# A change to a kernel

A Trainium2 kernel in raw Bass. Each change is traced through the code before it is run; then its result is given, and at the end why.

## The inputs

From the reference program:

~~~python
D_MODEL = 1024
BATCH = 1
SEQ = 256
DEPTH = 1
GRID_W = 64
CTX_LEN = 256
N_HEADS = 6
QK_NOPE_DIM = 128
QK_ROPE_DIM = 64
V_HEAD_DIM = 128
Q_LORA_RANK = 384
KV_LORA_RANK = 256
MLA_WIDTH = N_HEADS * V_HEAD_DIM
FOURIER_GROUPS = 4
FOURIER_GROUP_DIM = 64
FOURIER_WIDTH = FOURIER_GROUPS * FOURIER_GROUP_DIM
MIX_WIDTH = MLA_WIDTH + FOURIER_WIDTH
IN_PROJ_WIDTH = FOURIER_WIDTH + Q_LORA_RANK + KV_LORA_RANK + QK_ROPE_DIM
ROPE_BASE = 10000.0
Q_BLOCK = 128
N_EXPERTS = 32
TOP_K = 4
D_FF = 1024
SWIGLU_LIMIT = 7.0
SWIGLU_ALPHA = 1.702
EXPERT_BLOCK = 128
RMS_EPS = 1e-6
N_MOD = 6
DEPTH_2 = 2
HEAD_DIM = 64
MOBA_HEADS = D_MODEL // (2 * HEAD_DIM)
MOBA_BLOCK = 256
MOBA_TOPK = 3
NSA_HEADS = D_MODEL // (2 * HEAD_DIM)
NSA_KV_GROUPS = 2
NSA_HEADS_PER_GROUP = NSA_HEADS // NSA_KV_GROUPS
NSA_CMP_BLOCK = 32
NSA_CMP_STRIDE = 16
NSA_CMP_HIDDEN = 256
NSA_SLC_BLOCK = 64
NSA_TOPN = 16
NSA_WINDOW = 512
NSA_FORCE_SCORE = 1e6
FOX_HEADS = D_MODEL // HEAD_DIM
NEG_INF = -1e30
def setup_inputs(seed=0):
    out = dict(first_inputs(seed))
    for name, value in second_inputs(seed + 1).items():
        if name != "x":
            out[name + "_2"] = value
    return out
def setup_inputs(seed=0):
    import zlib
    import numpy as np
    out = dict(_drawn_inputs(seed))
    spreads = {}
    factors = {'norm_ffn_post': 3.228,
     'norm_q_lat': 7.241,
     'norm_kv_lat': 2.799,
     'b_router': 2.773,
     'b_gate': 8.0,
     'b_up': 8.0,
     'b_down': 8.0,
     'mix_norm_2': 5.627,
     'cmp_pos_k_2': 8.0,
     'final_norm_2': 2.869}
    for name, (base, spread) in spreads.items():
        noise = np.random.default_rng([zlib.crc32(name.encode()), seed]).standard_normal(out[name].shape)
        drawn = base * np.exp(spread * noise) if base else spread * noise
        out[name] = __import__('jax').numpy.asarray(drawn.astype(out[name].dtype))
    for name, factor in factors.items():
        out[name] = (out[name] * factor).astype(out[name].dtype)
    return out
~~~

## The kernel

This version passes the check below. Parts that the changes do not touch are left out, as marked.

~~~python
import math
from contextlib import ExitStack
import numpy as np
import concourse.bass as bass
import concourse.mybir as mybir
F32 = mybir.dt.float32
I32 = mybir.dt.int32
U32 = mybir.dt.uint32
ALU = mybir.AluOpType
ACT = mybir.ActivationFunctionType
AX = mybir.AxisListType.X
P = 128
D = 1024
C = D // P
SEQ = 256
# ... lines 16 to 26 left out
PASSES = EXPERTS + SPARE + 1
# ... lines 28 to 38 left out
EPS2 = 1e-5
# ... lines 40 to 61 left out
        at, n = CONST[name]
# ... lines 63 to 80 left out
    half = ROPE // 2
# ... lines 82 to 111 left out
def keep_busy(m, pe, bank, n, at=0):
# ... lines 113 to 118 left out
class Memory:
# ... lines 120 to 127 left out
    def sem(self, name):
        context = self.nc.semaphore(name)
        s = context.__enter__()
        self.of_stage.append((context, s))
        return s
# ... lines 133 to 139 left out
def cst(m, name, rows=P, lo=0, n=None):
    at, width = CONST[name]
    src = m.consts
    if at >= LASTING:
        src, at = m.early, at - LASTING
    return src[0:rows, at + lo:at + (width if n is None else lo + n)]
def col(m, name, i=0, n=1):
    at, _ = ROWS[name]
# ... lines 148 to 157 left out
def stage_first(nc, m, t):
# ... lines 159 to 180 left out
    index = s.sb("index", [P, QT, 8], U32)
    x, xT, hT, ps, ring = m.x, m.xT, m.hT, m.ps, m.ring
    low = ring[:, 24:36, :].rearrange("p a n -> p (a n)")
# ... lines 184 to 196 left out
    wide = early_tile(2 * D)
# ... lines 198 to 201 left out
    rows = uT.rearrange("p j n -> p (j n)")[:, 0:P]
# ... lines 203 to 208 left out
    probT = wide[:, D:2 * D].rearrange("p (k n) -> p k n", k=4)
# ... lines 210 to 220 left out
    acc = ring[:, 12:16, :].rearrange("p a n -> p (a n)")
    w_out = ring[:, 0:8, :]
    mix = ring[:, 16:18, :].rearrange("p a n -> p (a n)").rearrange("p (k n) -> p k n", k=4)
    sq = ring[:, 18, :].rearrange("p (k n) -> p k n", k=2)
# ... lines 225 to 231 left out
    SCALE = (NOPE + ROPE) ** -0.5
    BANKS = (6, 7, 0, 1)
    consts_in, late_in, rows_in, x_in, ctx_in, tab_in, up_in, wf_in, acc_in, wout_in, router_in = (
        m.sem(n) for n in ("consts_in", "late_in", "rows_in", "x_in", "ctx_in", "tab_in", "up_in", "wf_in", "acc_in", "wout_in",
                           "router_in"))
# ... lines 237 to 242 left out
        m.sem(n) for n in ("rows_t", "cols_ready", "ssum", "stds", "rstds", "normed", "x_ps", "copied_a", "copied_v", "silu_ready",
                           "silu_zero", "mods_ps", "mods_sb", "moda_ps"))
    modv_ready, gain_ready, h_a, h_v, line_ps, line_ready, proj_ps, proj_a, proj_v, var_ps, std_ok, rb_ok = (
        m.sem(n) for n in ("modv_ready", "gain_ready", "h_a", "h_v", "line_ps", "line_ready", "proj_ps", "proj_a", "proj_v", "var_ps",
                           "std_ok", "rb_ok"))
    rope_ps, rope_sb, rope_mul, rope_done, val_ps, val_sb, four_ps, four_sb, zeroed, modb_done = (
        m.sem(n) for n in ("rope_ps", "rope_sb", "rope_mul", "rope_done", "val_ps", "val_sb", "four_ps", "four_sb", "zeroed", "modb_done"))
    qk_ps, qk_sb, s_ps, s_max, s_neg, s_exp, s_inv, s_prob, pt_ps, pt_a, pt_v, pv_ps, pv_sb = (
        m.sem(n) for n in ("qk_ps", "qk_sb", "s_ps", "s_max", "s_neg", "s_exp", "s_inv", "s_prob", "pt_ps", "pt_a", "pt_v", "pv_ps",
                           "pv_sb"))
    msum_ps, msum_sb, modc_ps, modc_raw, modc_ok, crow_ps, sh_ps, sh_ok, mix_ps, mix_sb, mix_sq, mix_g, x1_mul, x1_ok, g2x_ok, x1_sq, x1_acc, lg_ps, part_ok, h2_ps, h2_ok = (
        m.sem(n) for n in ("msum_ps", "msum_sb", "modc_ps", "modc_raw", "modc_ok", "crow_ps", "sh_ps", "sh_ok", "mix_ps", "mix_sb", "mix_sq", "mix_g", "x1_mul",
                           "x1_ok", "g2x_ok", "x1_sq", "x1_acc", "lg_ps", "part_ok", "h2_ps", "h2_ok"))
# ... lines 256 to 260 left out
        at = r_at[0]
# ... lines 262 to 277 left out
    tmp = scratch((3, PASSES), EXPERTS)
# ... lines 279 to 282 left out
        m.sem(n) for n in ("logit_sb", "top8", "top_i", "top_f", "picked", "peak", "exped", "g_chain", "rank_ps", "key_ok", "more_chain",
                           "more_ps", "table_ok", "turned_ps", "turned_sb", "spread_ps", "spread_sb"))
    with nc.Block() as block:
# ... lines 286 to 345 left out
        def _(pe):
            ident, ones = cst(m, "ident"), cst(m, "ones")
# ... lines 348 to 648 left out
        def _(act):
# ... lines 650 to 731 left out
            def values(i, a):
                act.wait_ge(val_ps, i + 1)
                act.wait_ge(rb_ok, 3)
                act.activation(val[:, i, :], ps[:, a:a + 2, :].rearrange("p a n -> p (a n)")[:, 0:HEADS * VDIM], ACT.Copy,
                               scale=stats[:, 12 + i:13 + i]).then_inc(val_sb, 1)
# ... lines 737 to 744 left out
            def exp(h):
# ... lines 746 to 748 left out
                for i in range(QT):
                    act.activation(prob[:, h % 2, i, :], ps[:, 2 * (h % 2) + i, :], ACT.Exp, bias=top[:, 4 * h + i:4 * h + i + 1],
                                   scale=SCALE, accum_out=top[:, 4 * h + 2 + i:4 * h + 3 + i]).then_inc(s_exp, 1)
# ... lines 752 to 825 left out
        def _(v):
# ... lines 827 to 895 left out
            two = lambda a: a.rearrange("p (b n) -> p b n", b=1).to_broadcast([P, 2, SEQ])
# ... lines 897 to 982 left out
            def collect(k):
                v.wait_ge(x1_sq, k + 1)
                if k >= 2:
                    v.wait_ge(x1_acc, k - 1)
                v.tensor_tensor(acc1, acc1, sq[:, k % 2, :], ALU.add).then_inc(x1_acc, 1)
# ... lines 988 to 1084 left out
def stage_experts(nc, m, t):
    s = m.moe
    h2, ps = m.x, m.ps
# ... lines 1088 to 1103 left out
    def first_pass(eng, at, low=1):
        return eng.value_load(m.table[0:1, at], min_val=low, max_val=EXPERTS + SPARE)
    def last_before(eng, e):
        at = slice(PASSES + 1 + EXPERTS + e, PASSES + 2 + EXPERTS + e) if isinstance(e, int) else bass.ds(e + (PASSES + 1 + EXPERTS), 1)
# ... lines 1108 to 1112 left out
    with nc.Block() as block:
# ... lines 1114 to 1151 left out
        def _(pe):
# ... lines 1153 to 1163 left out
            def biases(parts):
                for half in range(2):
                    for part, bank in parts:
                        a = EXPERTS * part
                        mm = pe.matmul(ps[SLOTS * half:SLOTS * (half + 1), bank, :], now[a:a + EXPERTS, :],
                                       m.brows[a:a + EXPERTS, half * 512:(half + 1) * 512], start=True, stop=False,
                                       skip_group_check=True)
                mm.then_inc(bias_ps, 1)
            def arrived(v, turn, k):
                q, times = expert_part(v, k)
                pe.wait_ge(m.part_in[q], turn * 32 + 16 * times)
# ... lines 1175 to 1177 left out
            def expand(bank, part, v, turn):
                for c in range(C):
                    if c % 4 == 0:
                        arrived(v, turn, 2 * part + c // 4)
                    for half in range(2):
                        mm = pe.matmul(ps[SLOTS * half:SLOTS * (half + 1), bank, :], xs[:, c % 4, c // 4 * SLOTS:(c // 4 + 1) * SLOTS],
                                       weights(v, 8 * part + c)[:, half * 512:(half + 1) * 512], start=False, stop=(c == C - 1),
                                       skip_group_check=True)
                    if c % 4 == 3:
                        mm.then_inc(w_free, 1)
# ... lines 1188 to 1202 left out
            def one_pass(i, v, turn):
# ... lines 1204 to 1227 left out
                for f in range(C):
                    if f % 4 == 0:
                        arrived(v, turn, 4 + f // 4)
                    for half in range(2):
                        mm = pe.matmul(ps[SLOTS * half:SLOTS * (half + 1), Y, :], actT[:, f % 4, f // 4 * SLOTS:(f // 4 + 1) * SLOTS],
                                       weights(v, 16 + f)[:, half * 512:(half + 1) * 512], start=(f == 0), stop=(f == C - 1),
                                       skip_group_check=True)
# ... lines 1235 to 1241 left out
            with pe.Fori(0, EXPERTS // 3) as turn:
                for v in range(3):
                    first = first_pass(pe, bass.ds(turn * 3 + (PASSES + 1 + v), 1), v)
# ... lines 1245 to 1308 left out
class Attend:
    def __init__(self, m, banks, prob, probT, top):
        self.m, self.banks, self.prob, self.probT, self.top = m, banks, prob, probT, top
        self.s_ps, self.biased, self.peaked, self.neg, self.exped, self.inv, self.gated, self.ready, self.pt_ps, self.taken, self.pv_ps, self.stored = (
            m.sem(f"at_{n}") for n in ("s_ps", "biased", "peaked", "neg", "exped", "inv", "gated", "ready", "pt_ps", "taken",
                                           "pv_ps", "stored"))
    def raw(self, u, i):
        S = self.banks(u)[0]
# ... lines 1317 to 1319 left out
    def scores(self, pe, u, q, k, extra=None):
        S = self.banks(u)[0]
# ... lines 1322 to 1360 left out
    def turn(self, pe, u):
        ident, T = cst(self.m, "ident"), self.banks(u)[1]
# ... lines 1363 to 1371 left out
    def take(self, act, u):
# ... lines 1373 to 1375 left out
        T = self.banks(u)[1]
        act.copy(self.probT[:, u % 2, :], self.m.ps[:, T:T + 2, :].rearrange("p a n -> p (a n)")[:, 0:768]).then_inc(self.taken, 1)
    def weigh(self, pe, u, pair, values, first=True, last=True):
# ... lines 1379 to 1381 left out
        bank = self.banks(u)[2] + pair % 2
# ... lines 1383 to 1392 left out
class Turnover:
    def __init__(self, m, n, sems, gain, banks, sq, acc):
        self.m, self.n, self.gain, self.banks, self.xT, self.sq, self.acc = m, n, gain, banks, m.xT, sq, acc
        self.pair_ps, self.x_ok, self.h_ok, self.sq_ok, self.acc_ok, self.scaled = sems
    def pair(self, k):
        return self.xT[:, 2 * k:2 * k + 2, :].rearrange("p a n -> p (a n)")
    def scalar(self, act):
        for k in range(4):
            act.wait_ge(self.x_ok, 4 * self.n + k + 1)
            for c in (2 * k, 2 * k + 1):
                act.activation(self.m.hT[:, c, :], self.xT[:, c, :], ACT.Copy, scale=col(self.m, self.gain[0], self.gain[1] + c)).then_inc(self.h_ok, 1)
            if k == 3:
                act.wait_ge(self.acc_ok, 3 * self.n + 1)
            act.activation(self.acc if k == 0 else self.sq[:, k % 2, :], self.pair(k), ACT.Square).then_inc(self.sq_ok, 1)
    def collect(self, v, k):
        v.wait_ge(self.sq_ok, 4 * self.n + k + 1)
        if k >= 2:
            v.wait_ge(self.acc_ok, 3 * self.n + k - 1)
        v.tensor_tensor(self.acc, self.acc, self.sq[:, k % 2, :], ALU.add).then_inc(self.acc_ok, 1)
    def add(self, v, k, src):
        v.tensor_tensor(self.pair(k), self.pair(k), src, ALU.add).then_inc(self.x_ok, 1)
        if k >= 2:
            self.collect(v, k - 1)
    def scale(self, v, k, src, scale, dst, done):
# ... lines 1417 to 1423 stand in the diff
            if scale is not None:
# ... lines 1425 to 1431 stand in the diff
            self.add(v, k, yg[:, 512 * k:512 * (k + 1)])
        self.collect(v, 3)
def stage_second(nc, m, t):
    s = Memory(nc)
    GROUPS, CHUNKS = DFF2 // 512, DFF2 // P
    PAIRS = CHUNKS // 2
    mixT = m.x[:].rearrange("p i n -> p (i n)").rearrange("p (c n) -> p c n", c=C)
    yg = m.x[:].rearrange("p i n -> p (i n)")
    xT, hT, ps, ring = m.xT, m.hT, m.ps, m.ring
    low = ring[:, 24:36, :].rearrange("p a n -> p (a n)")
    low_at = [0]
    def low_tile(*shape):
        n = math.prod(shape)
        v = low[:, low_at[0]:low_at[0] + n]
        low_at[0] += n
        return v.rearrange("p (a b) -> p a b", a=shape[0]) if len(shape) == 2 else v
    wide, valw = low_tile(4, D), low_tile(C * 280)
    prob, probT, pairs = low_tile(3, 768), low_tile(2, 768), low_tile(8, SEQ)
    def slots(a, n):
        a = (a + 12) % 24
        return ring[:, a:a + n, :]
    nv = s.sb("nv", [P, QT, 256])
    toe_last = s.sb("toe_last", [P, 768])
    sq = s.sb("sq2", [P, 2, 512])
    acc = s.sb("acc2", [P, 512])
# ... lines 1457 to 1459 left out
    small = s.sb("small2", [P, 24])
# ... lines 1461 to 1472 left out
    vbd = sq[:, 0, :].rearrange("p (h n) -> p h n", h=8)
    tmp = wide[:, 0, :].rearrange("p (a n) -> p a n", a=2)
# ... lines 1475 to 1482 stand in the diff
    fqT, fkT = (wide[:, 2 * j:2 * j + 2, :].rearrange("p b (f n) -> p (b f) n", f=4) for j in range(2))
    wv = valw.rearrange("p (c n) -> p c n", c=C)
    fv = valw[:, 0:2 * D].rearrange("p (i n) -> p i n", i=QT)
# ... lines 1486 to 1493 left out
    blocks = m.spare[:].rearrange("p (j k n) -> p j k n", j=2, k=16)
    y = wide[:, 2:4, :]
    def ring_cols(a, n=512):
        return slots(a, 4).rearrange("p a n -> p (a n)").rearrange("p (c n) -> p c n", c=C)
    w_kv, w_nq, w_mq, w_mk, w_mv = (ring_cols(a) for a in (0, 4, 8, 12, 0))
    cmp_w1 = slots(16, 8).rearrange("p a n -> p (a n)").rearrange("p (s j n) -> p s j n", s=2, j=16)
    w_out = [slots(16, 4), slots(20, 4)]
# ... lines 1501 to 1507 stand in the diff
        if h < 8:
            return toe_m[:, h:h + 2, :]
# ... lines 1510 to 1512 left out
    TILES = ("ksl", "nq0", "nv0", "nv1", "kwn", "kc", "vc", "nq1", "nq2", "hid", "nq3", "hidT", "mq0", "mk0", "w2", "mq1", "mv0",
             "mv1", "mk1", "mq2", "mk2", "mq3", "pc0", "pc1", "mk3")
    BY_ACT = ("nv0", "nv1", "mv0", "mv1", "hid", "hidT", "w2", "v00", "v01", "v10", "v11")
    FOX = ("fq0", "fk0", "fq1", "fk1", "fq2", "fk2", "v00", "v01", "fq3", "fk3", "fq4", "fk4", "fq5", "fk5", "v10", "v11",
           "fq6", "fk6", "fq7", "fk7")
    ORDER = TILES + FOX
    def place(name):
        n = ORDER.index(name)
        acts = sum(x in BY_ACT for x in ORDER[:n + 1])
        return n, acts, n + 1 - acts
    wv_in, toe_n_in, toe_m_in, cmp_in, small_in, mv_in, eout_in, oout_in, fox_in, row_in, out_done = (
# ... lines 1524 to 1530 stand in the diff
    proj_ps, got_a, got_v = m.sem("ev_proj_ps"), m.sem("ev_got_a"), m.sem("ev_got_v")
    gates_ok, blocks_ok, vbd_ok = m.sem("ev_gates_ok"), m.sem("ev_blocks_ok"), m.sem("ev_vbd_ok")
    c_ps, c_bias, c_peak, c_sub, c_exp, c_sum, c_inv, c_gated, c_ready, c_pt, c_taken = (
        m.sem(f"c_{n}") for n in ("ps", "bias", "peak", "sub", "exp", "sum", "inv", "gated", "ready", "pt", "taken"))
    st_ps, st_std, st_ok, fp_ps, fp_ok, fz_ps, z_ok, e_ok, lf_ok, cum_ps, cum_ok = (
        m.sem(f"od_{n}") for n in ("st_ps", "st_std", "st_ok", "fp_ps", "fp_ok", "fz_ps", "z_ok", "e_ok", "lf_ok", "cum_ps", "cum_ok"))
    sems = [m.sem(f"turn_{n}") for n in ("pair_ps", "x_ok", "h_ok", "sq_ok", "acc_ok", "scaled")]
    pair_ps = sems[0]
    turns = [Turnover(m, n, sems, gain, banks, sq, acc[:]) for n, (gain, banks) in enumerate((
        (("mix", 0), ()), (("mlp", 0), (6, 7, 0, 1)), (("mix", 8), (6, 7, 0, 1)), (("mlp", 8), (2, 3, 4, 5))))]
# ... lines 1541 to 1561 stand in the diff
            m.clear_last(pool)
            pool.memset(probC[:], NEG).then_inc(zeroed, 1)
            pool.memset(blocks[:, :, :, NCMP:32:16], 0.0).then_inc(zeroed, 1)
# ... lines 1565 to 1572 left out
            for half in (HI, LO):
                pool.tensor_scalar(y[:, 1, half], y[:, 1, half], small[:, 19:20], None, ALU.mult).then_inc(fdone_p, 1)
        @block.sync
        def _(sp):
# ... lines 1577 to 1580 left out
            def toeplitz(dst, h, n, done):
                for i in range(QT):
                    rows = bass.AP(t["toeplitz"].tensor, h * P * 512 + SEQ - 1 - P * i, [[510, P], [P * 512, n], [1, (i + 1) * P]])
                    sp.dma_start(dst[:, :, i * P:i * P + (i + 1) * P], rows).then_inc(done, 16)
# ... lines 1585 to 1595 left out
            sp.wait_ge(proj_ps, 1 + ORDER.index("vc"))
            sp.dma_start(w_mv, src[:, :, MV:MV + 512]).then_inc(mv_in, 16)
            sp.wait_ge(proj_ps, 1 + ORDER.index("nq3"))
            toeplitz(toe_m, 0, 8, toe_m_in)
            sp.wait_ge(proj_ps, 1 + ORDER.index("hid"))
            for j in range(2):
# ... lines 1602 to 1630 stand in the diff
                couple(0, c)
            sp.wait_ge(couple_ps, PAIRS - 2)
            sp.dma_start(w_fval[0], odd[:, :, 2 * D:2 * D + 512]).then_inc(fval_in[0], 16)
# ... lines 1634 to 1637 left out
            sp.wait_ge(proj_ps, 1 + ORDER.index("fk3"))
            for j in range(2):
                sp.dma_start(odd_w_out[j], stack(t["odd_w_out_2"][0, 512 * j:512 * j + 512, :])).then_inc(oout_in, 16)
            sp.wait_ge(proj_ps, 1 + ORDER.index("v01"))
            group(1, 0)
# ... lines 1643 to 1653 stand in the diff
            out = stack(t["out"][0])
            for i, half, done, n in ((1, HI, fdone_p, 1), (1, LO, fdone_p, 2), (0, HI, fdone_a, 1), (0, LO, fdone_v, 1)):
                sp.wait_ge(done, n)
# ... lines 1657 to 1659 left out
        def _(pe):
            ident, ones = cst(m, "ident"), cst(m, "ones")
            def bank_of(name, base):
                n, _, _ = place(name)
                if n >= 2:
                    _, a, v = place(ORDER[n - 2])
                    if ORDER[n - 2] in BY_ACT:
# ... lines 1667 to 1683 left out
            known = lambda c: None
# ... lines 1685 to 1696 left out
            def chunk_of(turn):
                return lambda c: pe.wait_ge(turn.h_ok, 8 * turn.n + c + 1)
# ... lines 1699 to 1843 left out
            outward(turns[1], (0, 1), (4, 5), first=True)
            weigh_m(9, 1)
            outward(turns[1], (0, 1), (6, 7))
# ... lines 1847 to 1849 left out
            outward(turns[1], (0, 1), (0,))
            weigh_m(10, 2)
            pe.wait_ge(attn.biased, 12)
            outward(turns[1], (2, 3), (4, 5, 6, 7, 0), first=True)
            attn.turn(pe, 11)
            pe.wait_ge(attn.stored, 6)
            outward(turns[1], (0, 1, 2, 3), (1,))
# ... lines 1857 to 1884 stand in the diff
                S, T = s4[:, c % 3], t4[c % 3]
                token, weight = {1: (A11, B11), 2: (A12, B21), 3: (S[:, 3, :], B22), 4: (A22, T[:, 3, :]), 5: (S[:, 0, :], T[:, 0, :]),
                                 6: (S[:, 1, :], T[:, 1, :]), 7: (S[:, 2, :], T[:, 2, :])}[n]
                return pe.matmul(product_bank(layer, n), token, weight, start=(c == 0), stop=(c == PAIRS - 1))
            def couple_ready(layer, c):
                pe.wait_ge(w2_in[c % 4], 64 * layer + 16 * (c // 4 + 1))
                pe.wait_ge(split_ok, 8 * (PAIRS * layer + c + 1))
            def last_products(layer, ns):
                for n in ns:
                    for c in (PAIRS - 2, PAIRS - 1):
                        mm = product(layer, n, c)
                    mm.then_inc(product_ps, 1)
            def downs(layer):
# ... lines 1898 to 1923 stand in the diff
            pe.wait_ge(block_ok, 2)
            for k in range(2):
# ... lines 1926 to 1934 left out
            def fox(name, w, at, h_ready=known):
                columns(fox_bank(name), w, at, h_ready, proj_ps)
# ... lines 1937 to 2017 left out
            outward(turns[3], (0, 1), (0, 1, 2, 3), first=True)
            weigh_f(6)
            outward(turns[3], (0, 1), (4, 5))
            pe.wait_ge(attn.biased, 20)
            outward(turns[3], (2, 3), (0, 1, 2, 3, 4, 5), first=True)
            attn.turn(pe, 19)
            pe.wait_ge(attn.stored, 15)
            outward(turns[3], (0, 1, 2, 3), (6,))
            weigh_f(7)
# ... lines 2027 to 2033 stand in the diff
                            mm = pe.transpose(ps[:, 2 + 2 * i + half, (c % 4) * P:(c % 4 + 1) * P], xT[:, c, i * P:(i + 1) * P], ident)
                        mm.then_inc(xb_ps, 1)
            ups(1, turns[3], between1)
            pe.wait_ge(xb_ok, 4)
# ... lines 2038 to 2040 left out
        def _(act):
            for k in range(4):
                if k >= 2:
                    act.wait_ge(yg_ok, 2 * k - 2)
                act.activation((acc[:], sq[:, 1, :], sq[:, 0, :], tmp[:, 0, :])[k], ps[:, 4 + k, :], ACT.Square).then_inc(y_sq, 1)
            act.wait_ge(y_var, 1)
            act.activation(r2b[:], ps[:, 2, 0:SEQ], ACT.Sqrt, scale=1.0 / D, bias=m.eps[:, 0:1]).then_inc(y_std, 1)
            turns[0].scalar(act)
            def deviations(n):
                act.wait_ge(st_ps, 2 * n + 1)
                act.activation(std[:], ps[:, 4, 0:SEQ], ACT.Sqrt, scale=1.0 / D, bias=m.eps[:, 1:2]).then_inc(st_std, 1)
                act.wait_ge(st_ps, 2 * n + 2)
                act.activation(small[:, 2:4], ps[:, 5, 0:2], ACT.Sqrt, scale=1.0 / D, bias=m.eps[:, 1:2]).then_inc(st_std, 1)
# ... lines 2054 to 2101 left out
            act.copy(probCT, ps[:, 2, 0:SEQ]).then_inc(c_taken, 1)
# ... lines 2103 to 2112 left out
            attn.take(act, 10)
            attn.exp(act, 11)
# ... lines 2115 to 2126 stand in the diff
                act.activation(first_sum, product_bank(layer, 1), ACT.Copy, scale=small[:, 8:9]).then_inc(first_ok, 1)
                act.activation(mid_sum[1], product_bank(layer, 1), ACT.Copy, scale=small[:, 9:10]).then_inc(first_ok, 1)
            turns[1].scalar(act)
            ups(0)
            first_product(0)
            turns[2].scalar(act)
            deviations(1)
            act.wait_ge(z_ok, 3)
            act.activation(e, e, ACT.Exp, scale=-1.0).then_inc(e_ok, 1)
# ... lines 2136 to 2175 left out
            for n, i in enumerate((1, 0)):
                for h, half in enumerate((HI, LO)):
                    act.wait_ge(block_ok, 4 + 2 * n + h + 1)
                    act.activation(sq[:, h, :], m.x[:, i, half], ACT.Square, accum_out=small[:, 10 + 2 * i + h:11 + 2 * i + h]).then_inc(fsq, 1)
                act.wait_ge(fsq, 2 * n + 2)
                act.wait_ge(fbias, n + 1)
                act.activation(small[:, 16 + i:17 + i], small[:, 11 + 2 * i:12 + 2 * i], ACT.Sqrt, scale=1.0 / D,
                               bias=small[:, 14 + i:15 + i]).then_inc(fstd, 1)
            act.wait_ge(fgain, 1)
            act.wait_ge(finv, 2)
            act.activation(y[:, 0, HI], y[:, 0, HI], ACT.Copy, scale=small[:, 18:19]).then_inc(fdone_a, 1)
        @block.vector
        def _(v):
# ... lines 2189 to 2196 left out
            v.wait_ge(y_std, 1)
            v.reciprocal(r2b[:], r2b[:]).then_inc(y_inv, 1)
# ... lines 2199 to 2204 stand in the diff
                v.wait_ge(st_std, 2 * n + 2)
                v.reciprocal(small[:, 4:6], small[:, 2:4]).then_inc(st_ok, 1)
            inverses(0)
            v.wait_ge(st_ok, 2)
            v.tensor_scalar(small[:, 6:8], small[:, 4:6], -1.0, None, ALU.mult).then_inc(st_ok, 1)
# ... lines 2210 to 2230 left out
            def biased(u, h):
# ... lines 2232 to 2317 left out
            biased(8, 0)
            key("mk2", mkT[:, 2, :])
            attn.norm(v, 8)
            query("mq3", mqT[:, 3, :])
            biased(9, 2)
# ... lines 2323 to 2328 left out
            key("mk3", mkT[:, 3, :])
            biased(10, 4)
# ... lines 2331 to 2348 stand in the diff
                v.tensor_tensor(S[:, 0, :], A21, A22, ALU.add).then_inc(split_ok, 1)
                v.tensor_tensor(T[:, 2, :], B22, B12, ALU.subtract).then_inc(split_ok, 1)
                v.wait_ge(split_ok, base + 2)
                v.tensor_tensor(T[:, 1, :], B22, T[:, 0, :], ALU.subtract).then_inc(split_ok, 1)
                v.tensor_tensor(S[:, 1, :], S[:, 0, :], A11, ALU.subtract).then_inc(split_ok, 1)
                v.tensor_tensor(S[:, 2, :], A11, A21, ALU.subtract).then_inc(split_ok, 1)
# ... lines 2355 to 2368 stand in the diff
            def scaled(layer, n, order, scale, other, out):
# ... lines 2370 to 2382 stand in the diff
            scaled(0, 6, None, r21, mid_sum[1], mid_sum[1]).then_inc(mid_ok, 1)
            v.wait_ge(mid_ok, 2)
# ... lines 2385 to 2392 left out
            turns[2].vector(v)
# ... lines 2394 to 2458 left out
            fox_query(7)
            attn.norm(v, 18)
# ... lines 2461 to 2469 stand in the diff
            scaled(1, 6, 2, r20, first_sum, mid_sum[0]).then_inc(mid_ok, 1)
            scaled(1, 6, None, r21, mid_sum[1], mid_sum[1]).then_inc(mid_ok, 1)
# ... lines 2472 to 2485 left out
            v.tensor_scalar(small[:, 15:16], small[:, 12:13], 1.0 / D, EPS2, ALU.mult, ALU.add).then_inc(fbias, 1)
# ... lines 2487 to 2505 left out
    m.cols = m.sb("cols", [P, NROWS])
# ... lines 2507 to 2513 left out
    m.hT = m.sb("hT", [P, C, SEQ])
    m.spare = m.sb("spare", [P, D])
# ... lines 2516 to 2518 left out
    m.ps = m.stack.enter_context(nc.psum_tensor("ps", [P, 8, 512], F32))
# ... lines 2520 to 2528 left out
def kernel(**inputs):
# ... lines 2530 to 2540 left out
    t["toeplitz"] = nc.dram_tensor("toeplitz", (16, P * 512), F32, kind="Internal").ap()
# ... lines 2542 to 2545 left out
~~~

## The check

Each version is built for the chip and then run in the instruction-level simulator with its race detector on. The run must end, and the outputs must be finite and agree with the reference within bounds. A version can fail by a data race, a semaphore race, a deadlock, NaN or inf, wrong values, a read of memory that it has not written, or a refusal by the build. The simulator fills memory that was never written with NaN and refuses most reads of bytes that still belong to an earlier tile.

## Change 1, to the kernel above

~~~diff
--- before.py
+++ after.py
@@ -1417,7 +1417,7 @@
         twice = scale.rearrange("p (a n) -> p a n", a=1).to_broadcast([P, 2, SEQ])
         v.tensor_tensor(dst.rearrange("p (a n) -> p a n", a=2), src.rearrange("p (a n) -> p a n", a=2), twice, ALU.mult).then_inc(self.scaled, 1)
         v.wait_ge(self.scaled, done)
-    def vector(self, v, scale=None, tmp=None):
+    def vector(self, v, scale=None, tmp=None, collects=True):
         for k in range(4):
             src = self.m.ps[:, self.banks[k], :]
             v.wait_ge(self.pair_ps, 4 * (self.n - 1) + k + 1)
@@ -1425,7 +1425,8 @@
                 self.scale(v, k, src, scale, tmp[:, k % 2, :], 4 + k + 1)
                 src = tmp[:, k % 2, :]
             self.add(v, k, src)
-        self.collect(v, 3)
+        if collects:
+            self.collect(v, 3)
     def arrive(self, v, yg, scale):
         for k in range(4):
             self.scale(v, k, yg[:, 512 * k:512 * (k + 1)], scale, yg[:, 512 * k:512 * (k + 1)], k + 1)
@@ -1475,8 +1476,8 @@
     mqT, nqT, mkT = (wide[:, j, :].rearrange("p (a n) -> p a n", a=4) for j in range(3))
     mv = wide[:, 3, :].rearrange("p (i n) -> p i n", i=QT)
     hid4 = slots(16, 8).rearrange("p a n -> p (a n)").rearrange("p (c n) -> p c n", c=CHUNKS)
-    t4 = [v.rearrange("p (j n) -> p j n", j=4) for v in (wide[:, 0:2, :].rearrange("p a n -> p (a n)"),
-                                                          wide[:, 2:4, :].rearrange("p a n -> p (a n)"), valw[:, 0:2 * D])]
+    t4 = [v.rearrange("p (j n) -> p j n", j=4) for v in (valw[:, 0:2 * D], wide[:, 0:2, :].rearrange("p a n -> p (a n)"),
+                                                          wide[:, 2:4, :].rearrange("p a n -> p (a n)"))]
     s4 = prob.rearrange("p a n -> p (a n)")[:, 0:1536].rearrange("p (b j n) -> p b j n", b=3, j=4)
     first_sum = prob.rearrange("p a n -> p (a n)")[:, 1536:2048]
     mid_sum = [probT.rearrange("p a n -> p (a n)")[:, 512 * i:512 * (i + 1)] for i in range(QT)]
@@ -1501,7 +1502,14 @@
     odd_w_out = [slots(0, 4), slots(12, 4)]
     toe_m = slots(4, 3).rearrange("p a n -> p (a n)").rearrange("p (h n) -> p h n", h=8)
     toe_n = m.early[:, 0:2304].rearrange("p (h n) -> p h n", h=6)
-    mlp_w1 = [[ring_cols(0), ring_cols(12)], [ring_cols(8), ring_cols(4)]]
+    mlp_w1 = [[ring_cols(a) for a in at] for at in ((0, 12, 8), (8, 4, 0))]
+    up_t = [[rows.rearrange("p a n -> p (a n)").rearrange("p (j k n) -> p j k n", j=4, k=4) for rows in two]
+            for two in ((slots(4, 4), wide), (wide, slots(12, 4)))]
+    up_s = [m.spare[:, 0:512], m.spare[:, 512:D], sq[:, 1, :], sq[:, 0, :]]
+    up_s = [a.rearrange("p (k n) -> p k n", k=4) for a in up_s]
+    spare_sums = probT.rearrange("p a n -> p (a n)")
+    first_up = [spare_sums[:, SEQ * j:SEQ * (j + 1)].rearrange("p (i n) -> p i n", i=2) for j in range(2)]
+    u2, u3, u4 = (spare_sums[:, SEQ * j:SEQ * (j + 1)].rearrange("p (i n) -> p i n", i=2) for j in (2, 3, 4))
     mlp_w2 = [[slots(a, 2) for a in at] for at in ((8, 10, 4, 6), (0, 2, 12, 14))]
     w_fq, w_fk, w_fval = [ring_cols(0), ring_cols(16)], [ring_cols(12), ring_cols(20)], [ring_cols(8), ring_cols(4)]
     def toe(h):
@@ -1524,7 +1532,7 @@
         m.sem(f"s_{n}") for n in ("wv_in", "toe_n_in", "toe_m_in", "cmp_in", "small_in", "mv_in", "eout_in", "oout_in", "fox_in",
                                   "row_in", "out_done"))
     fval_in, fqk_in = [m.sem(f"s_fval_in{j}") for j in range(2)], [[m.sem(f"s_{n}{j}_in") for j in range(2)] for n in ("fq", "fk")]
-    w1_in, w2_in = [m.sem(f"s_w1{b}_in") for b in range(2)], [m.sem(f"s_w2{b}_in") for b in range(4)]
+    w1_in, w2_in = [m.sem(f"s_w1{b}_in") for b in range(3)], [m.sem(f"s_w2{b}_in") for b in range(4)]
     zeroed = m.sem("zeroed")
     y_sq, y_var, y_std, y_inv, yg_ok = (m.sem(f"in_{n}") for n in ("y_sq", "y_var", "y_std", "y_inv", "yg_ok"))
     attn = Attend(m, lambda u: (0, 2, 4) if u < 12 else (4, 6, 0), prob, probT, top)
@@ -1541,21 +1549,34 @@
     up_ps, relu_ok, sqr_ok, var_ps, var_ok, r2_ok, split_ok, couple_ps, product_ps, first_ok, mid_ok, block_ok = (
         m.sem(f"mlp_{n}") for n in ("up_ps", "relu_ok", "sqr_ok", "var_ps", "var_ok", "r2_ok", "split_ok", "couple_ps", "product_ps",
                                     "first_ok", "mid_ok", "block_ok"))
+    up_t_ok, up_s_ok, up_first, up_sum = (m.sem(f"mlp_{n}") for n in ("up_t_ok", "up_s_ok", "up_first", "up_sum"))
     xb_ps, xb_ok, fsq, fbias, fstd, finv, fgain, pgain, fdone_p, fdone_a, fdone_v = (
         m.sem(f"fin_{n}") for n in ("xb_ps", "xb_ok", "fsq", "fbias", "fstd", "finv", "fgain", "pgain", "done_p", "done_a", "done_v"))
-    UP = ((2, 4), (6, 0))
+    UP = (((2, 3, 4, 5), (6, 7, 0, 1)), ((6, 7, 0, 1), (2, 3, 4, 5)))
+    UP_AT = {1: (0, 0), 6: (0, SEQ), 2: (1, 0), 7: (1, SEQ), 5: (2, 0), 4: (2, SEQ), 3: (3, 0)}
+    W1_TURNS = (3, 3, 2)
     PRODUCTS = ((1, 6, 7, 5, 3, 4, 2), (1, 6, 7, 5, 4, 3, 2))
     BANKS = ((6, 7, 0, 2, 3, 4, 5), (2, 3, 4, 5, 6, 7, 0))
     HI, LO = slice(0, 512), slice(512, D)
     W1 = [stack(t["mlp_w1_2"][layer]) for layer in range(2)]
-    W2 = [t["mlp_w2_2"][layer].rearrange("(h c p) n -> p h c n", p=P, h=2) for layer in range(2)]
+    W2 = [t["mlp_w2_2"][layer].rearrange("(g h i p) n -> p g i h n", p=P, h=2, i=2) for layer in range(2)]
     def product_bank(layer, n):
         return ps[:, BANKS[layer][PRODUCTS[layer].index(n)], :]
     def quarters(layer, c):
         w = mlp_w2[layer][c % 4]
         return w[:, 0, LO], w[:, 0, HI], w[:, 1, LO], w[:, 1, HI]
     def hidden(c):
-        return hid4[:, c, 0:P], hid4[:, c + PAIRS, 0:P], hid4[:, c, P:SEQ], hid4[:, c + PAIRS, P:SEQ]
+        low = 4 * (c // 2) + c % 2
+        return hid4[:, low, 0:P], hid4[:, low + 2, 0:P], hid4[:, low, P:SEQ], hid4[:, low + 2, P:SEQ]
+    def up_quarters(layer, g):
+        w = mlp_w1[layer][g % 3]
+        return w[:, 0:4, 0:SEQ], w[:, 0:4, SEQ:], w[:, 4:C, 0:SEQ], w[:, 4:C, SEQ:]
+    TOKENS = (hT[:, 0:4, 0:P], hT[:, 4:C, 0:P], hT[:, 0:4, P:SEQ], hT[:, 4:C, P:SEQ])
+    def up_place(layer, g, n):
+        b, at = UP_AT[n]
+        return ps[:, UP[layer][g % 2][b], at:at + SEQ].rearrange("p (i n) -> p i n", i=2)
+    def up_bank_done(layer, g, b):
+        return 4 * (GROUPS * layer + g) + (4 if g == 0 else b + 1)
     with nc.Block() as block:
         @block.gpsimd
         def _(pool):
@@ -1602,29 +1623,29 @@
                 sp.dma_start(w_out[j], stack(t["even_w_out_2"][0, 512 * j:512 * j + 512, :])).then_inc(eout_in, 16)
             sp.wait_ge(proj_ps, 1 + ORDER.index("mv1"))
             def group(layer, g):
-                sp.dma_start(mlp_w1[layer][g % 2], W1[layer][:, :, 512 * g:512 * g + 512]).then_inc(w1_in[g % 2], 16)
+                sp.dma_start(mlp_w1[layer][g % 3], W1[layer][:, :, 512 * g:512 * g + 512]).then_inc(w1_in[g % 3], 16)
             def couple(layer, c):
-                sp.dma_start(mlp_w2[layer][c % 4], W2[layer][:, :, c, :]).then_inc(w2_in[c % 4], 16)
+                sp.dma_start(mlp_w2[layer][c % 4], W2[layer][:, c // 2, c % 2, :, :]).then_inc(w2_in[c % 4], 16)
             group(0, 0)
-            sp.wait_ge(proj_ps, 1 + ORDER.index("mq3"))
-            couple(0, 0)
-            couple(0, 1)
             sp.wait_ge(proj_ps, 1 + ORDER.index("mk3"))
             group(0, 1)
-            sp.wait_ge(attn.biased, 12)
-            couple(0, 2)
-            couple(0, 3)
+            group(0, 2)
             odd = stack(t["odd_w_in_2"][0])
             sp.wait_ge(pair_ps, 4)
             sp.dma_start(wf, odd[:, :, 3 * D - 16:]).then_inc(fox_in, 16)
             sp.dma_start(bf, bcast_row(t["odd_b_forget_2"], 16)).then_inc(fox_in, 16)
             sp.dma_start(final_row, bcast_row(t["final_norm_2"], D)).then_inc(row_in, 16)
-            for g in range(2, GROUPS):
-                sp.wait_ge(up_ps, g - 1)
+            for g in range(3, GROUPS):
+                sp.wait_ge(up_ps, 4 * (g - 2))
                 group(0, g)
-            sp.wait_ge(up_ps, GROUPS - 1)
+            sp.wait_ge(up_ps, 4 * (GROUPS - 2))
+            couple(0, 0)
+            couple(0, 1)
+            sp.wait_ge(up_ps, 4 * (GROUPS - 1))
+            couple(0, 2)
+            couple(0, 3)
             sp.dma_start(w_fq[0], odd[:, :, 0:512]).then_inc(fqk_in[0][0], 16)
-            sp.wait_ge(up_ps, GROUPS)
+            sp.wait_ge(up_ps, 4 * GROUPS)
             sp.dma_start(w_fk[0], odd[:, :, D:D + 512]).then_inc(fqk_in[1][0], 16)
             for c in range(4, PAIRS):
                 sp.wait_ge(couple_ps, c - 3)
@@ -1643,11 +1664,16 @@
             sp.wait_ge(proj_ps, 1 + ORDER.index("v11"))
             group(1, 1)
             sp.wait_ge(pair_ps, 12)
-            for c in range(4):
-                couple(1, c)
-            for g in range(2, GROUPS):
-                sp.wait_ge(up_ps, GROUPS + g - 1)
+            group(1, 2)
+            for g in range(3, GROUPS):
+                sp.wait_ge(up_ps, 4 * (GROUPS + g - 2))
                 group(1, g)
+            sp.wait_ge(up_ps, 4 * (2 * GROUPS - 2))
+            couple(1, 0)
+            couple(1, 1)
+            sp.wait_ge(up_ps, 4 * 2 * GROUPS)
+            couple(1, 2)
+            couple(1, 3)
             for c in range(4, PAIRS):
                 sp.wait_ge(couple_ps, PAIRS - 2 + c - 3)
                 couple(1, c)
@@ -1857,28 +1883,54 @@
             weigh_m(11, 3)
             pe.wait_ge(attn.stored, 8)
             outward(turns[1], (0, 1, 2, 3), (2, 3), last=True)
-            def up(layer, g, fs=range(4), h_ready=known, done=True):
-                bank = UP[layer][g % 2]
-                for f in fs:
-                    for c in range(C):
-                        if f == 0:
-                            h_ready(c)
-                        mm = pe.matmul(ps[:, bank + f // 2, (f % 2) * SEQ:(f % 2 + 1) * SEQ], mlp_w1[layer][g % 2][:, c, f * P:(f + 1) * P],
-                                       hT[:, c, :], start=(c == 0), stop=(c == C - 1))
-                if done:
-                    mm.then_inc(up_ps, 1)
+            def up_product(layer, g, n, opens, ready=None):
+                B11, B12, B21, B22 = up_quarters(layer, g)
+                A11, A12, A21, A22 = TOKENS
+                T = up_t[layer][g % 2]
+                token, weight = {1: (A11, B11), 2: (A12, B21), 3: (up_s[3], B22), 4: (A22, T[:, 3]), 5: (up_s[0], T[:, 0]),
+                                 6: (up_s[1], T[:, 1]), 7: (up_s[2], T[:, 2])}[n]
+                out = up_place(layer, g, n)
+                for k in range(4):
+                    if ready is not None:
+                        ready(k)
+                    for i in range(2):
+                        mm = pe.matmul(out[:, i, :], weight[:, k, i * P:(i + 1) * P], token[:, k, :],
+                                       start=(opens and k == 0 and i == 0), stop=(k == 3), skip_group_check=True)
+                return mm
             def ups(layer, turn, between):
-                pe.wait_ge(w1_in[0], 64 * layer + 16)
-                up(layer, 0, fs=(0, 1), h_ready=chunk_of(turn), done=False)
+                arrived = chunk_of(turn)
+                pe.wait_ge(w1_in[0], 16 * (W1_TURNS[0] * layer + 1))
+                up_product(layer, 0, 1, True, arrived)
+                up_product(layer, 0, 2, True, lambda k: arrived(4 + k))
+                pe.wait_ge(up_t_ok, 4 * (GROUPS * layer + 1))
+                up_product(layer, 0, 4, True)
                 between()
-                up(layer, 0, fs=(2, 3))
-                pe.wait_ge(w1_in[1], 64 * layer + 16)
-                pe.wait_ge(var_ok, layer + 1)
-                up(layer, 1)
-                for g in range(2, GROUPS):
-                    pe.wait_ge(w1_in[g % 2], 64 * layer + 16 * (g // 2 + 1))
-                    pe.wait_ge(relu_ok, GROUPS * layer + g - 1)
-                    up(layer, g)
+                pe.wait_ge(up_s_ok, 4 * layer + 1)
+                up_product(layer, 0, 5, False).then_inc(up_ps, 1)
+                pe.wait_ge(up_s_ok, 4 * layer + 2)
+                up_product(layer, 0, 6, False).then_inc(up_ps, 1)
+                pe.wait_ge(up_s_ok, 4 * layer + 3)
+                up_product(layer, 0, 3, True).then_inc(up_ps, 1)
+                pe.wait_ge(up_s_ok, 4 * layer + 4)
+                up_product(layer, 0, 7, False).then_inc(up_ps, 1)
+                for g in range(1, GROUPS):
+                    pe.wait_ge(w1_in[g % 3], 16 * (W1_TURNS[g % 3] * layer + g // 3 + 1))
+                    pe.wait_ge(up_t_ok, 4 * (GROUPS * layer + g + 1))
+                    if g >= 2:
+                        pe.wait_ge(up_sum, 7 * (GROUPS * layer + g - 1))
+                    elif layer == 1:
+                        pe.wait_ge(xb_ok, 4)
+                    if g == 3:
+                        pe.wait_ge(var_ok, layer + 1)
+                    up_product(layer, g, 1, True)
+                    up_product(layer, g, 6, False).then_inc(up_ps, 1)
+                    up_product(layer, g, 2, True)
+                    up_product(layer, g, 7, False).then_inc(up_ps, 1)
+                    up_product(layer, g, 5, True)
+                    up_product(layer, g, 4, False).then_inc(up_ps, 1)
+                    up_product(layer, g, 3, True).then_inc(up_ps, 1)
+                    if g == 1:
+                        variance_columns(turn, UP[layer][1][3], SEQ)
             def product(layer, n, c):
                 B11, B12, B21, B22 = quarters(layer, c)
                 A11, A12, A21, A22 = hidden(c)
@@ -1898,26 +1950,24 @@
                 for c in range(PAIRS - 2):
                     couple_ready(layer, c)
                     for n in PRODUCTS[layer]:
-                        if c == 0 and n == 5:
-                            pe.wait_ge(relu_ok, GROUPS * (layer + 1) - 1)
-                        if c == 0 and n == 4:
-                            pe.wait_ge(relu_ok, GROUPS * (layer + 1))
+                        if c == 0 and n in (1, 6, 7, 5):
+                            pe.wait_ge(up_sum, 7 * (GROUPS * (layer + 1) - 1) + {1: 1, 6: 3, 7: 6, 5: 7}[n])
                         mm = product(layer, n, c)
                     mm.then_inc(couple_ps, 1)
                 couple_ready(layer, PAIRS - 2)
                 couple_ready(layer, PAIRS - 1)
-            def variance_columns(turn, bank):
+            def variance_columns(turn, bank, at):
                 pe.wait_ge(turn.acc_ok, 3 * turn.n + 3)
                 for i in range(QT):
                     for half in range(2):
-                        mm = pe.matmul(ps[:, bank, i:i + 1], acc[:, half * SEQ + i * P:half * SEQ + (i + 1) * P], ones[:, 0:1],
-                                       start=(half == 0), stop=(half == 1))
+                        mm = pe.matmul(ps[:, bank, at + i:at + i + 1], acc[:, half * SEQ + i * P:half * SEQ + (i + 1) * P], ones[:, 0:1],
+                                       start=False, stop=(half == 1), skip_group_check=True)
                 mm.then_inc(var_ps, 1)
             def turned(k, i):
                 for d in (2 * k, 2 * k + 1):
                     mm = pe.transpose(ps[:, turns[2].banks[k], (d % 2) * SEQ + i * P:(d % 2) * SEQ + (i + 1) * P], m.x[:, i, d * P:(d + 1) * P], ident)
                 return mm
-            ups(0, turns[1], lambda: variance_columns(turns[1], 4))
+            ups(0, turns[1], lambda: None)
             pe.wait_ge(turns[1].x_ok, 8)
             downs(0)
             last_products(0, (1, 6, 7, 5, 3, 4))
@@ -2027,7 +2077,6 @@
             pe.wait_ge(attn.stored, 16)
             outward(turns[3], (0, 1, 2, 3), (7,), last=True)
             def between1():
-                variance_columns(turns[3], 0)
                 for i in range(QT):
                     for half in range(2):
                         for c in range(4 * half, 4 * half + 4):
@@ -2115,12 +2164,23 @@
             attn.store(act, 10, 6, mixT[:, 2, :])
             attn.take(act, 11)
             attn.store(act, 11, 7, mixT[:, 3, :])
+            def first_of_group(layer, g):
+                n = GROUPS * layer + g
+                act.wait_ge(up_ps, up_bank_done(layer, g, 0))
+                if g >= 2:
+                    act.wait_ge(up_sum, 7 * (n - 2) + 2)
+                act.copy(first_up[g % 2], up_place(layer, g, 1)).then_inc(up_first, 1)
+            def activate(layer, g):
+                n = GROUPS * layer + g
+                h = hid4[:, 4 * g:4 * g + 4, :].rearrange("p f n -> p (f n)")
+                act.wait_ge(up_sum, 7 * n + 7)
+                act.activation(h, h, ACT.Relu).then_inc(relu_ok, 1)
+                act.wait_ge(relu_ok, n + 1)
+                act.activation(h, h, ACT.Square).then_inc(sqr_ok, 1)
             def ups(layer):
                 for g in range(GROUPS):
-                    act.wait_ge(up_ps, GROUPS * layer + g + 1)
-                    bank = UP[layer][g % 2]
-                    act.activation(hid4[:, 4 * g:4 * g + 4, :].rearrange("p f n -> p (f n)"),
-                                   ps[:, bank:bank + 2, :].rearrange("p a n -> p (a n)"), ACT.Relu).then_inc(relu_ok, 1)
+                    first_of_group(layer, g)
+                    activate(layer, g)
             def first_product(layer):
                 act.wait_ge(product_ps, 7 * layer + 1)
                 act.wait_ge(r2_ok, layer + 1)
@@ -2199,6 +2259,50 @@
             v.wait_ge(y_inv, 1)
             v.wait_ge(yg_ok, 8)
             turns[0].arrive(v, yg, r2b[:])
+            def up_weights(layer, g):
+                B11, B12, B21, B22 = up_quarters(layer, g)
+                T, n = up_t[layer][g % 2], GROUPS * layer + g
+                v.wait_ge(w1_in[g % 3], 16 * (W1_TURNS[g % 3] * layer + g // 3 + 1))
+                if g >= 2:
+                    v.wait_ge(up_ps, 4 * (n - 1))
+                v.tensor_tensor(T[:, 0], B12, B11, ALU.subtract).then_inc(up_t_ok, 1)
+                v.tensor_tensor(T[:, 2], B22, B12, ALU.subtract).then_inc(up_t_ok, 1)
+                v.wait_ge(up_t_ok, 4 * n + 1)
+                v.tensor_tensor(T[:, 1], B22, T[:, 0], ALU.subtract).then_inc(up_t_ok, 1)
+                v.wait_ge(up_t_ok, 4 * n + 3)
+                v.tensor_tensor(T[:, 3], B21, T[:, 1], ALU.subtract).then_inc(up_t_ok, 1)
+            def up_tokens(layer, turn):
+                A11, A12, A21, A22 = TOKENS
+                v.wait_ge(turn.h_ok, 8 * turn.n + C)
+                v.tensor_tensor(up_s[0], A21, A22, ALU.add).then_inc(up_s_ok, 1)
+                v.wait_ge(up_s_ok, 4 * layer + 1)
+                v.tensor_tensor(up_s[1], up_s[0], A11, ALU.subtract).then_inc(up_s_ok, 1)
+                turn.collect(v, 3)
+                v.wait_ge(turn.acc_ok, 3 * turn.n + 3)
+                v.wait_ge(up_s_ok, 4 * layer + 2)
+                v.tensor_tensor(up_s[3], A12, up_s[1], ALU.subtract).then_inc(up_s_ok, 1)
+                v.tensor_tensor(up_s[2], A11, A21, ALU.subtract).then_inc(up_s_ok, 1)
+            def up_sums(layer, g):
+                n = GROUPS * layer + g
+                rows, cols = (slice(4 * g, 4 * g + 2), slice(4 * g + 2, 4 * g + 4)), (slice(0, P), slice(P, SEQ))
+                v.wait_ge(up_ps, up_bank_done(layer, g, 0))
+                v.wait_ge(up_first, n + 1)
+                first = first_up[g % 2]
+                v.tensor_tensor(u2, up_place(layer, g, 6), first, ALU.add).then_inc(up_sum, 1)
+                v.wait_ge(up_ps, up_bank_done(layer, g, 1))
+                v.tensor_tensor(hid4[:, rows[0], cols[0]], up_place(layer, g, 2), first, ALU.add).then_inc(up_sum, 1)
+                v.wait_ge(up_sum, 7 * n + 1)
+                v.tensor_tensor(u3, up_place(layer, g, 7), u2, ALU.add).then_inc(up_sum, 1)
+                v.wait_ge(up_ps, up_bank_done(layer, g, 2))
+                v.tensor_tensor(u4, up_place(layer, g, 5), u2, ALU.add).then_inc(up_sum, 1)
+                v.wait_ge(up_sum, 7 * n + 3)
+                v.tensor_tensor(hid4[:, rows[1], cols[1]], up_place(layer, g, 5), u3, ALU.add).then_inc(up_sum, 1)
+                v.tensor_tensor(hid4[:, rows[0], cols[1]], up_place(layer, g, 4), u3, ALU.add).then_inc(up_sum, 1)
+                v.wait_ge(up_ps, up_bank_done(layer, g, 3))
+                if g == 1:
+                    v.wait_ge(var_ps, layer + 1)
+                v.wait_ge(up_sum, 7 * n + 4)
+                v.tensor_tensor(hid4[:, rows[1], cols[0]], up_place(layer, g, 3), u4, ALU.add).then_inc(up_sum, 1)
             def inverses(n):
                 v.wait_ge(st_std, 2 * n + 1)
                 v.reciprocal(rb[:], std[:]).then_inc(st_ok, 1)
@@ -2331,18 +2435,17 @@
             attn.norm(v, 10)
             biased(11, 6)
             attn.norm(v, 11)
-            turns[1].vector(v)
-            def square(layer, g):
-                v.wait_ge(relu_ok, GROUPS * layer + g + 1)
-                h = hid4[:, 4 * g:4 * g + 4, :]
-                v.tensor_tensor(h, h, h, ALU.mult).then_inc(sqr_ok, 1)
+            up_weights(0, 0)
+            turns[1].vector(v, collects=False)
             def split(layer, c):
                 B11, B12, B21, B22 = quarters(layer, c)
                 A11, A12, A21, A22 = hidden(c)
                 S, T = s4[:, c % 3], t4[c % 3]
                 base = 8 * (PAIRS * layer + c)
                 v.wait_ge(w2_in[c % 4], 64 * layer + 16 * (c // 4 + 1))
-                v.wait_ge(sqr_ok, GROUPS * layer + 5 + c // 4)
+                v.wait_ge(sqr_ok, GROUPS * layer + c // 2 + 1)
+                if c in (1, 2):
+                    v.wait_ge(up_ps, 4 * GROUPS if layer == 0 else 4 * (2 * GROUPS - 1))
                 if c >= 3:
                     v.wait_ge(couple_ps, (PAIRS - 2) * layer + c - 2)
                 v.tensor_tensor(T[:, 0, :], B12, B11, ALU.subtract).then_inc(split_ok, 1)
@@ -2355,14 +2458,16 @@
                 v.wait_ge(split_ok, base + 5)
                 v.tensor_tensor(T[:, 3, :], B21, T[:, 1, :], ALU.subtract).then_inc(split_ok, 1)
                 v.tensor_tensor(S[:, 3, :], A12, S[:, 1, :], ALU.subtract).then_inc(split_ok, 1)
-            def splits(layer):
-                for g in range(6):
-                    square(layer, g)
+            def expand(layer, turn):
+                up_tokens(layer, turn)
+                for g in range(1, GROUPS):
+                    up_weights(layer, g)
+                    up_sums(layer, g - 1)
+                    if g == 2:
+                        inverse_variance(layer, UP[layer][1][3], SEQ)
                 split(layer, 0)
-                square(layer, 6)
-                split(layer, 1)
-                square(layer, 7)
-                for c in range(2, PAIRS):
+                up_sums(layer, GROUPS - 1)
+                for c in range(1, PAIRS):
                     split(layer, c)
             r20, r21 = small[:, 8:9], small[:, 9:10]
             x11, x12, x21, x22 = m.x[:, 0, LO], m.x[:, 0, HI], m.x[:, 1, LO], m.x[:, 1, HI]
@@ -2370,13 +2475,12 @@
                 if order is not None:
                     v.wait_ge(product_ps, 7 * layer + order)
                 return v.scalar_tensor_tensor(out, product_bank(layer, n), scale, other, ALU.mult, ALU.add)
-            def inverse_variance(layer, bank):
+            def inverse_variance(layer, bank, at):
                 v.wait_ge(var_ps, layer + 1)
-                v.tensor_scalar(small[:, 8:10], ps[:, bank, 0:2], 1.0 / D, EPS2, ALU.mult, ALU.add).then_inc(var_ok, 1)
+                v.tensor_scalar(small[:, 8:10], ps[:, bank, at:at + 2], 1.0 / D, EPS2, ALU.mult, ALU.add).then_inc(var_ok, 1)
                 v.wait_ge(var_ok, layer + 1)
                 v.reciprocal(small[:, 8:10], small[:, 8:10]).then_inc(r2_ok, 1)
-            inverse_variance(0, 4)
-            splits(0)
+            expand(0, turns[1])
             v.wait_ge(r2_ok, 1)
             v.wait_ge(first_ok, 2)
             scaled(0, 6, 2, r20, first_sum, mid_sum[0]).then_inc(mid_ok, 1)
@@ -2461,9 +2565,9 @@
             fox_key(7)
             fox_biased(7)
             attn.norm(v, 19)
-            turns[3].vector(v)
-            inverse_variance(1, 0)
-            splits(1)
+            up_weights(1, 0)
+            turns[3].vector(v, collects=False)
+            expand(1, turns[3])
             v.wait_ge(r2_ok, 2)
             v.wait_ge(first_ok, 4)
             v.wait_ge(xb_ok, 4)
~~~

### Trace

1. Hunks in order.
 - `Turnover.vector` gains `collects`.
 - `t4` is rotated, so `t4[0]` is `valw` and `t4[1]`, `t4[2]` are `wide`.
 - `mlp_w1` gets three buffers per layer. `up_t`, `up_s`, `first_up`, `u2`, `u3`, `u4` are new views on ring slots, `wide`, `m.spare`, `sq` and `probT`.
 - `w1_in` becomes three semaphores. `up_t_ok`, `up_s_ok`, `up_first`, `up_sum` are new.
 - `UP` becomes four banks per group. `W2` and `hidden` are reindexed.
 - sync: the `group` and `couple` order and waits change.
 - tensor: `up` becomes seven `up_product`s. `variance_columns` moves to group 1.
 - scalar: copies product 1 and does Relu and Square.
 - vector: weight and token combinations, sums, and `expand`.

2. Constants. The old `64 * layer` over two buffers gives 4 groups each, so GROUPS is 8, CHUNKS 32 and PAIRS 16. `g % 3` over 0..7 gives counts 3, 3, 2, equal to `W1_TURNS`. Layer 1 group 5 waits `w1_in[2]` for 16*(2+1+1) = 64, the fourth DMA there. It agrees.

3. Algebra. T0 = B12-B11, T1 = B22-T0, T2 = B22-B12, T3 = B21-T1; S0 = A21+A22, S1 = S0-A11, S2 = A11-A21, S3 = A12-S1.
 - C11 = P1+P2, u2 = P1+P6, u3 = u2+P7, u4 = u2+P5.
 - C22 = P5+u3, C21 = P4+u3 (T3 has its sign reversed, so plus is right), C12 = P3+u4.
 - `rows` are features and `cols` tokens. C21 (high tokens, low features) goes to `rows[0], cols[1]`; C12 to `rows[1], cols[0]`. Values are right.

4. Second weights. `(g h i p)` puts chunk 4g+2h+i at h; `hidden(c)` takes `low = 4*(c//2)+c%2` and `low+2`. For c=15: 29 and 31. The DMA slice `[:, c // 2, c % 2, :, :]` is [P,2,1024], the shape of `slots(a, 2)`. The pairing matches.

5. Accumulation bits. Does `start` only on `k == 0 and i == 0` leave other columns stale? The Trainium skill states that a first matmul clears the bits of the whole bank over the quadrants written, and later ones overwrite where clear. Products 1, 2, 5 and 3 open banks 0..3 in groups 1..7; 6, 7 and 4 follow with `opens` False. In group 0, product 4 opens bank 2 and 5 follows. Each bank is opened once per group, before its second product. The variance columns at 256 and 257 lie behind product 3's opening, which used columns 0..255. Half 0 overwrites and half 1 adds.

6. PSUM collisions. Group 0 increments `up_ps` only after `between()`, and `up_bank_done` demands all 4; later groups give b+1.
 - The scalar copy reads bank 0, then the vector engine waits `up_first, n + 1` before reading it.
 - Group g reuses the banks of g-2 behind `up_sum` 7*(8*layer+g-1), all seven sums of g-2.
 - Variance writes bank 3 of group 1 after its `up_ps`; the vector read waits `var_ps, layer + 1`, and group 3 waits `var_ok`.
 - Group 0 of layer 0 opens banks 2..5 after `attn.stored, 8`. Group 1 opens 6, 7, 0, 1 after all eight `arrived` waits; those follow `x_ok`, so the adds have read those banks.

7. Down products after group 7. Layer 0 group 7 holds banks 6, 7, 0, 1; products 1, 6, 7 go to banks 6, 7, 0 and wait `up_sum` 49+1, +3, +6. Bank 6 is last read by sum 1, bank 7 by sum 3, bank 0 by sum 6. Layer 1 group 7 holds 2..5, and products 1, 6, 7, 5 go there with +1, +3, +6, +7. This is exact.

8. Ring slots, layer 0.
 - `up_t[0][0]` is slots 4..7, where `toe_m` lay. Its readers `biased(...)` run on the vector queue before `up_weights(0, 0)`, with that queue's own wait on `attn.biased` in `attn.peak` in between, so the overwrite follows the reads.
 - `group(0, 2)` takes slots 8..11 after mk3, later than mq3, the last reader of `w_mq`.
 - `couple(0, 0)`, `couple(0, 1)` overwrite slots 8..11 at `up_ps` 24, groups 0..5 done; the last user is group 5.
 - `couple(0, 2)`, `couple(0, 3)` overwrite slots 4..7 at 28, group 6 done. `w_fq[0]` overwrites slots 0..3 at the same point.
 - `w_fk[0]` takes slots 12..15 at 32, after group 7.

9. Layer 1.
 - `up_weights(1, 0)` writes `wide`, holding `fqT` and `fkT`, before `turns[3].vector`. It follows `attn.norm(v, 19)`, the last unit; the norm body is left out, but normalising needs that unit's scores.
 - `group(1, 2)` overwrites `odd_w_out[0]` behind `pair_ps` 12, the end of turn 3.
 - `up_t[1][1]` overwrites `odd_w_out[1]` after `h_ok` 32, which follows the same pairs.
 - Couples 0, 1 wait for 56 (group 5 done) and couples 2, 3 for 64 (group 7 done).

10. `sq` as `up_s[2]` and `up_s[3]`. The last square is in `sq[:, 1]`. `turn.collect(v, 3)` reads it, and `acc_ok, 3 * turn.n + 3` is awaited before the `up_s[2]` write. `sq[:, 0]` was read by `collect(2)` inside `add` for k=3. The tensor engine waits `up_s_ok` +1, +2, +3, +4 for S0, S1, S3, S2, the issue order on the vector queue.

11. `probT` scratch. 512+768 = 1280 of 1536 columns. `first_up[g % 2]` is rewritten after `up_sum` 7*(n-2)+2, its second and last reader. `u3` waits 7n+1, C22 waits 7n+3, C12 waits 7n+4. `mid_sum` is written only after the last products, downstream of every sum.

12. Deadlock. Vector order: tokens, weights 1, sums 0, weights 2, sums 1, ..., weights 7, sums 6, `split(layer, 0)`, sums 7.
 - Weights 2 wait `up_ps` 4; group 0 needs only weights 0 and the tokens.
 - Sums 1 wait `up_first` 2, after scalar's `activate` of group 0, needing `up_sum` 7, already given.
 - `split(0, 0)` needs couple 0, issued at `up_ps` 24, and `sqr_ok` 1; group 7 needs neither.
 - Splits 1, 2 write `wide` at `up_ps` 32 in layer 0 (group 7 uses it) and 60 in layer 1 (group 6 uses it).

13. New wait in layer 1: group 1 waits `xb_ok, 4`, since `between1` fills banks 2..5. The incrementing lines are left out. If the copies stood after scalar's `ups(1)`, a cycle would follow; nothing printed places them there, and `xb_ps` is given before group 0 ends.

14. `m.spare` holds `blocks`. Its write as `up_s` follows `h_ok` of turn 1, after all of that layer's attention matmuls. Placement of `final_row` is left out, so an overlap cannot be shown.

15. Operands. Every new sum has one PSUM input and one SBUF input, fp32, partition 0. Shapes are [P,2,128], [P,4,256] and [P,4,128] throughout. Legal.

16. Weighing. No printed line fails. The riskiest access is the reuse of `wide` by splits 1 and 2, closed by the `up_ps` wait for `c in (1, 2)`. The left-out `xb_ok` and `m.spare` users carry what doubt remains. The forecast is a pass.

Verdict before the run: it passes the check (chance of passing: 77 in 100).

### Result

The version passed the check. It also gave the right result on a Trainium2 chip.

## Why change 1 passed

A near version failed with a data race:

~~~text
PsumBankConflict: PSUM bank conflict (core 0): DVE READ(ps) and the earlier PE WRITE(ps) both use PSUM bank 1, partitions 0-31, and nothing orders them: the earlier instruction is PE instruction #3589 and engine DVE is only synchronized with PE instructions through #3585.
Prior Instruction I-3598 :  PE Matmult out=[dt.float32@ps_set+769:[[4096, 128], [1, 1]]] in=[dt.float32@consts_sb_set+128:[[1536, 128], [1, 1]], dt.float32@acc2_set+384:[[512, 128], [1, 128]]] start_tensor_calc=False stop_tensor_calc=True tile_size=(128, 128) tile_position=(0, 0)  update:S[mlp_var_ps]++1
[cut]
~~~

From that version to this one:

~~~diff
--- before.py
+++ after.py
@@ -2300,4 +2300,6 @@
                 v.tensor_tensor(hid4[:, rows[0], cols[1]], up_place(layer, g, 4), u3, ALU.add).then_inc(up_sum, 1)
                 v.wait_ge(up_ps, up_bank_done(layer, g, 3))
+                if g == 1:
+                    v.wait_ge(var_ps, layer + 1)
                 v.wait_ge(up_sum, 7 * n + 4)
                 v.tensor_tensor(hid4[:, rows[1], cols[0]], up_place(layer, g, 3), u4, ALU.add).then_inc(up_sum, 1)
~~~

The tightest place is group 1's last bank. `up_product(layer, g, 3, True).then_inc(up_ps, 1)` reports product 3, and straight after it `variance_columns(turn, UP[layer][1][3], SEQ)` has the tensor engine write columns 256 and 257 of the same bank, bank 1 in layer 0. The seventh sum of `up_sums(layer, 1)` reads product 3 there. `up_bank_done(layer, g, 3)` covers product 3 and nothing later. The added `v.wait_ge(var_ps, layer + 1)` holds the read until the last variance matmul. The wait inside `inverse_variance` comes only after `up_sums` of group 1, too late for that read.

The near version lacks just that wait. Its message names the write `ps_set+769`, which is 512 + 257, bank 1 column 257, with `mlp_var_ps`. Four variance matmuls end at #3589, so #3585 fits product 3's last matmul. The vector instruction is cut, so the seventh sum is likely the reader.

The rule is in the message and in the Trainium skill on PSUM: two engines need ordering per bank and quadrant, even at disjoint columns. The near version on a chip: not run.

The trace in hindsight. The forecast was right. Step 6 decided it: "the vector read waits `var_ps, layer + 1`". It does not say whether that is the seventh sum or `inverse_variance`, both of which have the wait, and step 16 names the reuse of `wide` as riskiest instead. Steps 9, 13 and 14 rest on left-out lines (the norm body, the `xb_ok` increments, the users of `m.spare`); the pass shows no failure from them in the simulated run.

To carry over. When extra matmuls are placed in spare columns of a PSUM bank after the semaphore increment that reports the bank, check that every other engine reading any column of that bank and quadrant waits for the later matmuls too, or that the tensor engine waits for that read before it issues them.
